# A change to a kernel

A Trainium2 kernel in Tile. Each change is traced through the code before it is run; then its result is given, and at the end why.

## The inputs

From the reference program:

~~~python
D_MODEL = 1024
BATCH = 1
SEQ = 2048
DEPTH = 1
MLSTM_HEADS = 4
MLSTM_HEAD_DIM = 128
MLSTM_WIDTH = MLSTM_HEADS * MLSTM_HEAD_DIM
MLSTM_CHUNK = 128
N_GATES = 4 * MLSTM_HEADS
MLA_HEADS = 4
QK_NOPE = 128
QK_ROPE = 64
V_HEAD = 128
Q_LORA = 256
KV_LORA = 128
MLA_WIDTH = MLA_HEADS * V_HEAD
Q_BLOCK = 128
ROPE_THETA = 10000.0
D_MIX = MLSTM_WIDTH + MLA_WIDTH
OFF_Q = 0
OFF_K = OFF_Q + MLSTM_WIDTH
OFF_V = OFF_K + MLSTM_WIDTH
OFF_O = OFF_V + MLSTM_WIDTH
OFF_G = OFF_O + MLSTM_WIDTH
OFF_CQ = OFF_G + N_GATES
OFF_CKV = OFF_CQ + Q_LORA
OFF_KR = OFF_CKV + KV_LORA
IN_COLS = OFF_KR + QK_ROPE
D_FF = 2816
CONV_WIDTH = 3
PLE_DIM = 256
EPS = 1e-6
kernel_name = 'hybrid_mlstm_mla_convffn_block'
_drawn_inputs = setup_inputs
def setup_inputs(seed: int = 0) -> dict:
    key = jax.random.key(seed)
    ks = jax.random.split(key, 24)
    f32 = jnp.float32
    def nrm(k, shape, scale):
        return jax.random.normal(k, shape, f32) * scale
    def gain(k, shape):
        return 1.0 + 0.02 * jax.random.normal(k, shape, f32)
    gate_i = nrm(ks[4], (DEPTH, 2, MLSTM_HEADS), 0.1)
    gate_f = jnp.linspace(3.0, 6.0, MLSTM_HEADS, dtype=f32) + nrm(ks[5], (DEPTH, 2, MLSTM_HEADS), 0.1)
    b_gates = jnp.stack([gate_i, gate_f], axis=2).reshape(DEPTH, N_GATES)
    return {
        'x': nrm(ks[0], (BATCH, SEQ, D_MODEL), 1.0),
        'p': nrm(ks[1], (DEPTH, BATCH, SEQ, PLE_DIM), 1.0),
        'ln_mix_g': gain(ks[2], (DEPTH, D_MODEL)),
        'w_in': nrm(ks[3], (DEPTH, D_MODEL, IN_COLS), D_MODEL ** -0.5),
        'b_gates': b_gates,
        'conv_qk_w': nrm(ks[6], (DEPTH, CONV_WIDTH, 2 * MLSTM_WIDTH), CONV_WIDTH ** -0.5),
        'conv_qk_b': nrm(ks[7], (DEPTH, 2 * MLSTM_WIDTH), 0.02),
        'mlstm_norm_g': gain(ks[8], (DEPTH, MLSTM_WIDTH)),
        'q_norm_g': gain(ks[9], (DEPTH, Q_LORA)),
        'w_uq': nrm(ks[10], (DEPTH, Q_LORA, MLA_HEADS * (QK_NOPE + QK_ROPE)), Q_LORA ** -0.5),
        'kv_norm_g': gain(ks[11], (DEPTH, KV_LORA)),
        'w_ukv': nrm(ks[12], (DEPTH, KV_LORA, MLA_HEADS * (QK_NOPE + V_HEAD)), KV_LORA ** -0.5),
        'w_out': nrm(ks[13], (DEPTH, D_MIX, D_MODEL), D_MIX ** -0.5),
        'ln_ffn_g': gain(ks[14], (DEPTH, D_MODEL)),
        'w_up': nrm(ks[15], (DEPTH, D_MODEL, 2 * D_FF), D_MODEL ** -0.5),
        'conv_ffn_w': nrm(ks[16], (DEPTH, CONV_WIDTH, 2 * D_FF), CONV_WIDTH ** -0.5),
        'conv_ffn_b': nrm(ks[17], (DEPTH, 2 * D_FF), 0.02),
        'w_down': nrm(ks[18], (DEPTH, D_FF, D_MODEL), D_FF ** -0.5),
        'ple_norm_g': gain(ks[19], (DEPTH, D_MODEL)),
        'w_ple_gate': nrm(ks[20], (DEPTH, D_MODEL, D_MODEL), D_MODEL ** -0.5),
        'w_ple_proj': nrm(ks[21], (DEPTH, PLE_DIM, D_MODEL), PLE_DIM ** -0.5),
        'ple_post_g': gain(ks[22], (DEPTH, D_MODEL)),
        'final_g': gain(ks[23], (D_MODEL,)),
    }
def setup_inputs(seed=0):
    import zlib
    import numpy as np
    out = dict(_drawn_inputs(seed))
    spreads = {}
    factors = {'ln_mix_g': 4.211,
     'conv_qk_b': 64.0,
     'mlstm_norm_g': 31.963,
     'q_norm_g': 8.0,
     'kv_norm_g': 8.0,
     'ln_ffn_g': 4.344,
     'conv_ffn_b': 4.432,
     'ple_norm_g': 64.0,
     'ple_post_g': 56.512,
     'final_g': 8.462}
    for name, (base, spread) in spreads.items():
        noise = np.random.default_rng([zlib.crc32(name.encode()), seed]).standard_normal(out[name].shape)
        drawn = base * np.exp(spread * noise) if base else spread * noise
        out[name] = __import__('jax').numpy.asarray(drawn.astype(out[name].dtype))
    for name, factor in factors.items():
        out[name] = (out[name] * factor).astype(out[name].dtype)
    return out
~~~

## The kernel

This version passes the check below. Parts that the changes do not touch are left out, as marked.

~~~python
# ... lines 1 to 4 stand in the diff
from concourse import mybir
from concourse.masks import make_identity
from concourse._compat import with_exitstack
F32 = mybir.dt.float32
F32R = mybir.dt.float32r
BF16 = mybir.dt.bfloat16
AF = mybir.ActivationFunctionType
ALU = mybir.AluOpType
# ... lines 13 to 15 left out
P = 128
S = 2048
D = 1024
KT = D // P
NT = S // P
NH = 4
W_IN_COLS = 2512
OFF_K = 512
OFF_V = 1024
OFF_O = 1536
OFF_R = 2048
NREST = W_IN_COLS - OFF_R
# ... lines 28 to 31 left out
SB = 512
# ... lines 33 to 36 left out
def pause(n):
    for _ in range(n):
        yield
def _f(ap):
    return ap.bitcast(F32)
def _rot(kind, idx):
    idx = list(idx)
    i = 0
    while True:
        yield f"{kind}{idx[i % len(idx)]}"
        i += 1
class Block:
    def __init__(self, ctx, tc, d):
        self.ctx, self.tc, self.nc, self.d = ctx, tc, tc.nc, d
        nc = self.nc
        self.px = ctx.enter_context(tc.tile_pool(name="px", bufs=1))
        self.pw = ctx.enter_context(tc.tile_pool(name="pw", bufs=1))
        self.cst = ctx.enter_context(tc.tile_pool(name="cst", bufs=1))
        self.sm1 = ctx.enter_context(tc.tile_pool(name="sm1", bufs=1))
        self.smp = ctx.enter_context(tc.tile_pool(name="smp", bufs=12))
        self.place = ctx.enter_context(tc.tile_pool(name="place", bufs=1))
        self.dram = ctx.enter_context(tc.tile_pool(name="dram", bufs=1, space=DRAM))
        self.ident = self.cst.tile([P, P], F32, name="ident")
        make_identity(nc, self.ident)
        self.nhalf = self.cst.tile([P, 8], F32, name="nhalf")
        nc.vector.memset(self.nhalf, -0.5)
        self.gt = self.cst.tile([P, 16, 16], F32, name="gt")
        dt = self.dram.tile
        self.qk_d = dt([NT, P, 8, P], F32, name="qk_d")
        self.v_d = dt([NT, P, 512], F32, name="v_d")
        self.o_d = dt([NT, P, 512], F32, name="o_d")
# ... lines 68 to 73 stand in the diff
        self.row_d = dt([P, 2, P], F32, name="row_d")
        self.r_d = dt([S], F32, name="r_d")
        self.y_d = dt([NT, P, 8, P], F32, name="y_d")
        self.h1_d = dt([NT, P, D], F32, name="h1_d")
        self.x2_d = dt([P, KT, S], F32, name="x2_d")
        self.t_d = dt([2, 4, P, 4, 512], F32, name="t_d")
# ... lines 80 to 82 left out
    def at(self, tag, shape, dt=F32, name=None):
        pool = {"x": self.px, "w": self.pw}.get(tag[0], self.place)
        return pool.tile(shape, dt, name=name or f"pl_{tag}", tag=tag)
# ... lines 86 to 88 left out
    def split(self, src, hi, lo, act=True, sub=None):
        nc = self.nc
        if act:
            nc.scalar.copy(hi, src)
        else:
            nc.vector.tensor_copy(hi, src)
        (sub or nc.vector).tensor_tensor(lo, src, _f(hi), op=ALU.subtract)
    def split_g(self, src, g, hi, lo):
        nc = self.nc
        nc.scalar.activation(hi, src, AF.Copy, scale=g)
        nc.vector.scalar_tensor_tensor(lo, src, g, _f(hi), op0=ALU.mult, op1=ALU.subtract)
    def mm3(self, out, lh, ll, rh, rl, first, last, more=False):
        mm = lambda *a, **k: self.nc.tensor.matmul(*a, **k, skip_group_check=more)
        mm(out, ll, rh, start=first, stop=False)
        mm(out, lh, rl, start=False, stop=False)
        mm(out, lh, rh, start=False, stop=last)
# ... lines 105 to 111 left out
    def row_bcast(self, tile_, ap, n):
        self.nc.sync.dma_start(tile_, ap.unsqueeze(0).broadcast_to([P, n]))
        return tile_
    def run(self, out):
        def pools(es, side, *names):
            for n, b in names:
                setattr(self, "p" + n, es.enter_context(self.tc.tile_pool(
                    name=n, bufs=b, space=PSUM, side=side, reuse_waits="tile")))
# ... lines 120 to 137 left out
    def bank(self, shape=None, name="bk"):
        return self.psc.tile(shape or [P, 512], F32, name=name, tag="sc")
    def tbank(self, shape=None, name="tb"):
        return self.ptr.tile(shape or [P, 4, P], F32, name=name, tag="tr")
    def in_proj(self):
        nc, d = self.nc, self.d
        xh = [[self.at(f"x{4 * c + 2 * f}", [P, 4, 512], F32R, f"xh{c}{f}") for f in range(2)] for c in range(4)]
        xl = [[self.at(f"x{4 * c + 2 * f + 1}", [P, 4, 512], F32R, f"xl{c}{f}") for f in range(2)] for c in range(4)]
        wrot, rrot, trot, srot = _rot("w", range(9)), _rot("w", range(9, 13)), _rot("t", range(4)), _rot("s", range(3))
        w_in = d["w_in"][0].rearrange("(a b p) c -> a p b c", b=2, p=P)
        def load_w(c0, n, before=None):
            out, raws = [], []
            def load(k2):
                raw = self.at(next(rrot), [P, 2, 512], name="wraw")
                nc.sync.dma_start(raw[:, :, :n], w_in[k2, :, :, c0:c0 + n])
                raws.append(raw)
            if before:
                for k2 in range(3):
                    load(k2)
                before()
            for k2 in range(KT // 2):
                if k2 == len(raws):
                    load(k2)
                raw = raws[k2]
                for b in range(2):
                    w = self.at(next(wrot), [P, 2, 512], F32R, "wsp")
                    self.split_g(raw[:, b, :n], gcol[:, 2 * k2 + b:2 * k2 + b + 1], w[:, 0, :n], w[:, 1, :n])
                    out.append(w)
            return out
# ... lines 167 to 194 left out
        def rest(st):
            ps = nat(st, ws, NREST)
            rx = rcol[:, st:st + 1]
            for i, o in ((0, st), (8, NT - 1 - st)):
                nc.vector.scalar_tensor_tensor(self.gt[:, i:i + 8, o], ps[:, i:i + 8], rx, bg[:, i:i + 8],
# ... lines 200 to 202 left out
            sc = self.at(next(srot), [P, 6, 32], name="sc6")
# ... lines 204 to 222 left out
            return nn
        def turn_rest(st, nn):
# ... lines 225 to 231 stand in the diff
        nc.sync.dma_start(gcol, d["g_turned"])
        rcol = self.cst.tile([P, NT], F32, name="rcol")
# ... lines 234 to 241 left out
        ws = load_w(OFF_R, NREST, lambda: split_x(0, xq[0]))
        ssq_x(0, xq.pop(0))
        for st in range(NT + LAG_X):
            if st + 1 < NT:
                xq[st + 1] = load_x(st + 1)
            if st == 0:
                gn = self.at("t5", [P, 384], name="gn")
                self.row_bcast(gn[:, 0:256], d["q_norm_g"][0], 256)
                self.row_bcast(gn[:, 256:384], d["kv_norm_g"][0], 128)
                bg = self.row_bcast(self.cst.tile([P, 16], F32, name="bg"), d["b_gates"][0], 16)
# ... lines 252 to 258 left out
        ws = load_w(OFF_V, 512)
        for st in range(NT):
            ps = nat(st, ws, 512)
            if st < LAG_R:
                turn_rest(NT - LAG_R + st, nq.pop(NT - LAG_R + st))
            t = self.at(next(trot), [P, 512], name="vo")
            nc.vector.tensor_scalar(t, ps, rcol[:, st:st + 1], None, op0=ALU.mult)
            nc.sync.dma_start(self.v_d[st], t)
        ws = load_w(OFF_O, 512)
        go = self.row_bcast(self.at("t6", [P, 512], name="go"), d["mlstm_norm_g"][0], 512)
        for st in range(NT):
            ps = nat(st, ws, 512)
            t = self.at(next(trot), [P, 512], name="vo")
# ... lines 272 to 274 left out
        cw = self.at("w13", [32, P], name="cw")
        nc.sync.dma_start(cw[0:24], d["conv_qk_w"][0].rearrange("t (j p) -> (t j) p", p=P))
        nc.sync.dma_start(cw[24:32], d["conv_qk_b"][0].rearrange("(j p) -> j p", p=P))
        pc = self.tbank([P, 32])
        nc.tensor.transpose(pc, cw, self.ident[:32, :32])
# ... lines 280 to 286 stand in the diff
            nc.sync.dma_start(raw, d["w_in"][0, :, j * P:(j + 1) * P].rearrange("(k p) c -> p k c", p=P))
            out = []
            for f in range(2):
                w = self.at(next(wrot), [P, 4, 2, P], F32R, "wqk")
                for k in range(4):
                    kt = 4 * f + k
                    self.split_g(raw[:, kt], gcol[:, kt:kt + 1], w[:, k, 0], w[:, k, 1])
# ... lines 294 to 308 stand in the diff
                                               op0=ALU.mult, op1=ALU.add)
# ... lines 310 to 360 stand in the diff
        pool, tag = ((self.ptr, "tr"), (self.ppv, "pv"), (self.ptr, "tr"), (self.pml, "ml"))[self.ng % 4]
        return pool.tile(shape or [P, 512], F32, name=name, tag=tag)
    def load_kr(self):
        raws = []
        for c in range(2):
            raws.append(self.at(("w5", "w7")[c], [P, 1024], name="krr"))
            self.nc.sync.dma_start(raws[c], self.rest_d[:, 3, c * 1024:(c + 1) * 1024])
        return raws
    def split_kr(self, raws):
        self.kr2, self.krl = [self.at(f"x{14 + i}", [P, S], F32R, f"kr{i}") for i in range(2)]
        for c in range(4):
            sl = slice(c * 512, (c + 1) * 512)
            self.split(raws[c // 2][:, (c % 2) * 512:(c % 2) * 512 + 512], self.kr2[:, sl], self.krl[:, sl])
    def load_kv(self, i, place):
        raw = self.at(place, [P, 1024], name="kvr")
        hs = slice((i % 2) * 1024, (i % 2) * 1024 + 1024)
        self.nc.sync.dma_start(raw, self.vv_d.rearrange("p k c -> p (k c)")[:, hs] if i // 2 else self.rest_d[:, 2, hs])
        return raw
    def split_kv(self, raws, quarters):
        for i in quarters:
            a = i // 2
            if i % 2 == 0:
                t = [self.at(f"x{12 - 2 * a + b}", [P, S], F32R, f"kv{a}{b}") for b in range(2)]
                if a:
                    self.vh, self.vl = t
                else:
                    self.kh, self.kl = t
# ... lines 388 to 395 stand in the diff
        uq = self.at("w3", [P, NH, 256], name="uqt")
        nc.sync.dma_start(uq, d["w_uq_turned"])
        uk, uv = [self.at(("t4", "t5")[i], [P, NH, P], name="ukvt") for i in range(2)]
        for i, t in enumerate((uk, uv)):
            nc.sync.dma_start(t, d["w_ukv_turned"][:, i])
        self.wqr = []
        for kt in range(2):
            r = self.at(("w13", "w4")[kt], [P, 768], name="wqr")
            nc.sync.dma_start(r, d["w_uq"][0, kt * P:(kt + 1) * P, :])
            self.wqr.append(r)
        def load(h):
            r = self.at("w8", [P, D], name="wor")
            nc.sync.dma_start(r, d["w_out"][0, 512 + h * P:512 + (h + 1) * P, :])
            return r
        raw = load(0)
        yield from pause(3)
        for kt in range(2):
            ps = self.gbank([P, NH, P])
            for h in range(NH):
                mm(ps[:, h], uq[:, h, kt * P:(kt + 1) * P], uk[:, h], start=True, stop=True)
            nc.scalar.copy(self.wqr[kt].rearrange("p (h c) -> p h c", h=NH)[:, :, 0:P], ps)
            yield
        for h in range(NH):
            wh, wl = [self.at(t, [P, D], F32R, "woa") for t in ("w5", "w7")]
            self.split(raw, wh, wl)
            if h + 1 < NH:
                raw = load(h + 1)
            us = self.at(f"s{h % 2}", [P, 2, P], F32R, "uvs")
            self.split(uv[:, h], us[:, 0], us[:, 1])
# ... lines 425 to 433 left out
    def q_up(self):
        nc, d = self.nc, self.d
        wq = []
        for kt in range(2):
# ... lines 438 to 445 left out
        raw = load(0)
        for _ in range(3):
            yield
        for c in range(8):
            sl = slice(c * 256, (c + 1) * 256)
# ... lines 451 to 461 left out
            for t in range(2):
# ... lines 463 to 482 left out
                for i in range(2):
                    h = 2 * t + i
                    ws = slice(h * 192, h * 192 + P)
# ... lines 486 to 498 left out
    def gates(self):
        nc = self.nc
        gt = self.gt.rearrange("p (r f h) c -> p r f h c", r=2, f=2)
# ... lines 502 to 505 left out
        slots = iter([m[:, i] for m in mem for i in range(m.shape[1])])
# ... lines 507 to 532 left out
        pt = pbank()
# ... lines 534 to 556 left out
        pt = self.pml.tile([P, 2, 16], F32, name="gps", tag="ml")
        nc.tensor.matmul(pt, sel, mg, start=True, stop=True)
# ... lines 559 to 566 left out
        pt = self.pml.tile([P, 16], F32, name="gps", tag="ml")
# ... lines 568 to 571 left out
        pt = pbank()
# ... lines 573 to 597 left out
        pt = pbank()
        nc.tensor.transpose(pt, sb, self.ident)
        V.tensor_copy(cols["s"], pt)
    def mlstm(self):
        nc = self.nc
        mm = nc.tensor.matmul
        hc = lambda n, r, j: self.cols[n].rearrange("p (r c h) -> p r c h", r=2, h=NH)[:, r, j]
        mbank = lambda s: self.pml.tile(s, F32, name="mb", tag="ml")
        def load_v(c):
            v1 = self.at(f"t{c % 2}", [P, NH, 129], name="v1")
            nc.sync.dma_start(v1[:, :, 0:P], self.v_d[c].rearrange("p (h e) -> p h e", h=NH))
            nc.vector.memset(v1[:, :, P:129], 1.0)
            return v1
        def turn_k(kn, kT):
            pk = mbank([P, NH, P])
            for h in range(NH):
                nc.tensor.transpose(pk[:, h, :], kT[:, h, :], self.ident)
            nc.scalar.copy(kn, pk)
        def state(r, j, kk, v1, old, new):
            kn, kw = kk[:, 0], kk[:, 1]
            nc.vector.scalar_tensor_tensor(kw, kn, KSCALE, hc("w", r, j).unsqueeze(2).broadcast_to([P, NH, P]),
                                           op0=ALU.mult, op1=ALU.mult)
            yield from pause(3)
            for hp in range(2):
                ps = mbank([P, 2, 256])
                for i in range(2):
                    h = hp * 2 + i
                    mm(ps[:, i, 0:129], kw[:, h, :], v1[:, h, :], start=True, stop=True)
# ... lines 626 to 629 left out
                                                   op0=ALU.mult, op1=ALU.add)
                yield from pause(2)
# ... lines 632 to 641 stand in the diff
            yield
            new = self.at(f"t{4 + (c - 1) % 2}", [P, NH, 129], name="cb")
            yield from state(1, NT - 1 - c, kk, v1, cb, new)
# ... lines 645 to 648 left out
        for c in range(NT):
            qk = self.at(f"w{5 + c % 2}", [P, 8, P], name="qk")
            nc.sync.dma_start(qk, self.qk_d[c])
            v1 = load_v(c)
# ... lines 653 to 655 left out
            for r in range(2):
# ... lines 657 to 659 left out
                nc.sync.dma_start(rw.rearrange("p h a t -> p (h a t)"), rsrc.unsqueeze(0).broadcast_to([P, D]))
                rows.append(rw)
            og = self.at("t6", [P, 512], name="og")
            nc.sync.dma_start(og, self.o_d[c])
            if c < NT - 1:
                kk = self.at("w12", [P, 2, NH, P], name="kk")
# ... lines 666 to 669 left out
            mk2 = self.at("w9", [P, 2, NH, P], name="mk")
# ... lines 671 to 692 left out
            for r in range(2):
                j = c if r == 0 else NT - 1 - c
                for hp in range(2):
# ... lines 696 to 712 left out
                    yield from pause(3)
            if c < NT - 1:
                cn = self.at(f"t{2 + (c + 1) % 2}", [P, NH, 129], name="cf")
                yield from state(0, c, kk, v1, cf, cn)
# ... lines 717 to 724 left out
            yield from pause(4)
            pt = mbank([P, NH, P])
            for h in range(NH):
                nc.tensor.transpose(pt[:, h, :], hh[:, h, :], self.ident)
# ... lines 729 to 740 stand in the diff
            qv[h, pr] = q
        def split_q(h, pr):
            q = qv[h, pr]
            self.split(_f(q[:, 2]), q[:, 0], q[:, 1])
        class Tile:
            pass
        def score_bank(s, kb):
            h, qt = s.h, s.qt
            q = qv[h, qt // 2]
            o = (qt % 2) * P
            ks = slice(kb * 512, (kb + 1) * 512)
            ps = self.bank()
            mm(ps, q[:, 1, o:o + P], kh[:, ks], start=True, stop=False)
            mm(ps, q[:, 3, o:o + P], self.krl[:, ks], start=False, stop=False)
            mm(ps, q[:, 0, o:o + P], kl[:, ks], start=False, stop=False)
            mm(ps, q[:, 3, o:o + P], self.kr2[:, ks], start=False, stop=False)
            mm(ps, q[:, 0, o:o + P], kh[:, ks], start=False, stop=True)
            nc.vector.tensor_reduce(s.mx[:, kb:kb + 1], ps, axis=AX.X, op=ALU.max)
            s.banks.append(ps)
        def start(h, qt):
            s = Tile()
            s.h, s.qt, s.banks, s.p = h, qt, [], []
            s.mx = self.stat(4, "mx")
            return s
        def soft(s):
            s.nm = self.stat(1, "nm")
            nc.vector.tensor_reduce(s.nm, s.mx, axis=AX.X, op=ALU.max)
            nc.vector.tensor_scalar(s.nm, s.nm, -ASCALE, None, op0=ALU.mult)
            s.rs = self.stat(4, "rs")
        def expo(s, kb):
            if kb % 2 == 0:
                s.pe = self.at(next(prot), [P, 2, 512], name="pe")
            nc.scalar.activation(s.pe[:, kb % 2], s.banks[kb], AF.Exp, bias=s.nm, scale=ASCALE,
# ... lines 774 to 782 stand in the diff
                pts.append(self.at(next(ptrot), [P, 2, 4, 256], F32R, "pt"))
            t = self.tbank()
            for j in range(4):
                nc.tensor.transpose(t[:, j, :], s.p[kb][:, j * P:(j + 1) * P], self.ident)
            self.split(t, pts[kb][:, 0, :, o:o + P], pts[kb][:, 1, :, o:o + P])
        def pv(w, half):
            h, pr, pts = w.h, w.pr, w.pts
            if half == 0:
                w.ps = self.ppv.tile([P, 256], F32, name="ppv", tag="pv")
            vh, vl = self.vh, self.vl
            for kb in (2 * half, 2 * half + 1):
                for j in range(4):
                    kt = kb * 4 + j
                    ks = slice(kt * P, (kt + 1) * P)
# ... lines 797 to 814 stand in the diff
            due[0] += rate
            if due[0] >= 1:
# ... lines 817 to 835 stand in the diff
                load_q(seq[i + 3][0], seq[i + 3][1] // 2)
            nxt = start(*seq[i + 1]) if i + 1 < len(seq) else None
            if qt % 2 == 0 and i + 2 < len(seq):
                split_q(seq[i + 2][0], seq[i + 2][1] // 2)
            if nxt is None:
                self.ps0 = self.pml.tile([P, 512], F32, name="wo0", tag="ml")
                self.out_mm(self.ps0, self.y0, range(4), slice(0, 512))
            for op in order:
                if op == ".":
                    pump()
                elif op[0] == "s" and nxt:
                    score_bank(nxt, int(op[1]))
                elif op[0] == "t":
                    transp(cur, int(op[1]), pts)
                elif op == "X" and nxt:
# ... lines 851 to 857 stand in the diff
                    pend.h, pend.pr, pend.pts = h, qt // 2, pts
                    pv(pend, 0)
                elif op == "V" and pend is not None:
                    pv(pend, 1)
            if qt % 2:
# ... lines 863 to 868 stand in the diff
        nc = self.nc
        ssq = self.stat(1, "nt_s")
# ... lines 871 to 873 left out
    def transpose_out(self, xn, otag, dst, two=True):
        nc = self.nc
        if two:
            pt = self.two([P, KT, P], "nt_p")
            pt = (pt[:, 0:4], pt[:, 4:8])
        else:
            pt = (self.tbank(), self.tbank())
        xo = self.at(otag, [P, KT, P], name="nt_o")
        for f in range(2):
            for j in range(4):
                kt = f * 4 + j
                nc.tensor.transpose(pt[f][:, j, :], xn[:, kt * P:(kt + 1) * P], self.ident)
            nc.scalar.copy(xo[:, f * 4:f * 4 + 4], pt[f])
        nc.sync.dma_start(dst, xo)
    def load_wo(self, k):
        nc = self.nc
        raw = self.at("w13" if k < 4 else ("w13", "w12")[k % 2], [P, D], name="wor")
        nc.sync.dma_start(raw, self.d["w_out"][0, k * P:(k + 1) * P, :] if k < 4 else self.wo_d[k - 4])
        w = self.at(f"x{k}", [P, 2, D], F32R, f"wo{k}")
        self.split(raw, w[:, 0], w[:, 1])
        self.wo.append(w)
# ... lines 895 to 900 stand in the diff
            return y[:, :, 0:4], y[:, :, 4:8]
        ys = []
        for f in range(2):
            ys.append(self.at(("w4", "w9")[f], [P, 2, 4, P], F32R, "yhl"))
            self.split(yr[:, 4 * f:4 * f + 4], ys[f][:, 0], ys[f][:, 1])
        return ys
    def out_mm(self, ps, y, ks, fs):
        for k in ks:
            w = self.wo[k]
            yk = y[k // 4][:, :, k % 4]
            self.mm3(ps, yk[:, 0], yk[:, 1], w[:, 0, fs], w[:, 1, fs], k == 0, k == KT - 1)
    def out_proj(self):
# ... lines 913 to 917 left out
        for k in range(4, KT):
            self.load_wo(k)
# ... lines 920 to 927 stand in the diff
            if c == 5:
                self.load_taps()
            if c == 8:
# ... lines 931 to 940 stand in the diff
                self.up_prep(0)
                self.up_load(1)
            for hf in range(2):
                fs = slice(hf * 512, (hf + 1) * 512)
                begun = c == 0 and hf == 0
                ps = self.ps0 if begun else self.bank()
                self.out_mm(ps, y, range(4 if begun else 0, KT), fs)
# ... lines 948 to 953 left out
            y, xt = nxt
# ... lines 955 to 963 left out
    def ffn_taps(self):
# ... lines 965 to 968 left out
        for a, cw in enumerate(self.cw):
            pc = self.tbank([P, nct])
            nc.tensor.transpose(pc, cw, self.ident[:nct, :nct])
            nc.vector.tensor_copy(self.taps[:, a, :], pc)
    OPX = {"B11": (8, 9), "T1": (12, 13), "T2": (14, 15), "B21": (0, 1), "T3": (2, 3), "T4": (4, 5), "B22": (6, 7)}
    PAIRS = (("w3", "w4"), ("x10",), ("w5", "w6"), ("x11",), ("w8", "w9"))
# ... lines 975 to 980 stand in the diff
                kt, o = k + i // 2 * 4, t0 + i % 2 * SB
                r.append(self.at(f"t{i}", [P, SB], name="tsum"))
# ... lines 983 to 1004 stand in the diff
                o = b * 2 * SB + (int(n[2]) - 1) * SB
                src = self.x2_d[:, (int(n[1]) - 1) * 4 + k, o:o + SB]
            self.nc.sync.dma_start(raw, src)
            self.split(raw, hi[:, k], lo[:, k])
            yield
    def up_load(self, i):
        nc = self.nc
        b, c = divmod(i, NC2)
        w = lambda half, k0, k1: self.d["w_up"][0, k0 * P:k1 * P, (half * NC2 + c) * P:(half * NC2 + c + 1) * P].rearrange(
            "(k p) c -> p k c", p=P)
        tags = ("w12", "w13", "w0", "w1")
        self.raw = getattr(self, "raw", {})
        if b == 0:
            g, v = [self.at(t, [P, KT, P], name="fwr") for t in tags[i % 2 * 2:i % 2 * 2 + 2]]
            nc.sync.dma_start(g, w(0, 0, KT))
            nc.sync.dma_start(v, w(1, 0, KT))
            self.raw[i] = g, v
            return
        g = self.at(tags[0], [P, KT, P], name="fwr")
        nc.sync.dma_start(g, w(0, 0, KT))
        v = self.at(tags[1], [P, 4, P], name="fwr")
        nc.sync.dma_start(v, w(1, 4, KT))
# ... lines 1027 to 1029 left out
        self.raw[i] = g, v, sv, sg
    def up_pair(self, src):
        self.npair = getattr(self, "npair", -1) + 1
        tags = self.PAIRS[self.npair % 5]
        if len(tags) == 1:
            t = self.at(tags[0], [P, 2, D], F32R, "fw2")
            hi, lo = t[:, 0], t[:, 1]
        else:
            hi, lo = [self.at(t, [P, D], F32R, "fw1") for t in tags]
        self.split(src, hi, lo)
        return [(hi[:, o:o + SB], lo[:, o:o + SB]) for o in (0, SB)]
    def up_prep(self, i):
# ... lines 1042 to 1044 left out
        raw = self.raw.pop(i)
# ... lines 1046 to 1054 left out
        else:
            sv, sg = flat(raw[1]), g
            lo, hi = slice(0, SB), slice(SB, D)
# ... lines 1058 to 1070 left out
    def up(self):
# ... lines 1072 to 1074 left out
        T = slice(0, SB), slice(SB, 2 * SB)
        class Pair:
            pass
        def prod(out, w, x, more=False):
            wh, wl = w
            xh, xl = self.xop[x]
# ... lines 1081 to 1091 left out
        def conv(s):
            b, c = divmod(s.i, NC2)
            ts = []
            for half, u in enumerate((s.ug, s.uv)):
                ct = half * NC2 + c
                if b:
                    nc.vector.tensor_copy(u[:, 0:2], edge[:, ct])
                else:
                    nc.vector.memset(u[:, 0:2], 0.0)
                t = self.at(("w7", "w11")[half], [P, 2 * SB], name="fgv")
                nc.scalar.activation(t, u[:, 0:2 * SB], AF.Identity, bias=taps[:, 3, ct:ct + 1], scale=taps[:, 0, ct:ct + 1])
                for tap in (1, 2):
                    nc.vector.scalar_tensor_tensor(t, u[:, tap:tap + 2 * SB], taps[:, tap, ct:ct + 1], t,
                                                   op0=ALU.mult, op1=ALU.add)
                nc.scalar.copy(edge[:, ct], u[:, 2 * SB:2 * SB + 2])
                if half == 0:
                    nc.scalar.activation(t, t, AF.Silu)
                ts.append(t)
            tt(ts[1], ts[1], ts[0], op=ALU.mult)
            if b:
                nc.sync.dma_start(self.hid_d[c, :, 2 * SB - 1:4 * SB - 1], ts[1])
            else:
                nc.sync.dma_start(self.hid_d[c, :, 0:2 * SB - 1], ts[1][:, 1:])
        def turn(s, f):
# ... lines 1116 to 1119 left out
            for j in range(4):
                kt = f * 4 + j
# ... lines 1122 to 1126 left out
        sums = self.sums(1)
        for i in range(n):
            b, c = divmod(i, NC2)
            first, last = i == 0, i == NC2 - 1
# ... lines 1131 to 1151 left out
            prod(s.y, s.ops["S2"], "T2")
            s.ug = self.at(f"u{i % 2}", [P, 2 * SB + 2], name="ug")
            tt(s.ug[:, 2 + SB:2 + 2 * SB], s.p1, s.y, op=ALU.add)
            if first:
                load(0, "T3")
            if last:
                load(1, "T2")
# ... lines 1159 to 1163 left out
            nc.scalar.copy(s.ug[:, 2:2 + SB], x)
# ... lines 1165 to 1168 left out
            if prev:
                conv(prev)
            prod(s.y, s.ops["S3"], "T3", True)
            s.uv = self.at("u2", [P, 2 * SB + 2], name="uv")
            tt(s.uv[:, 2 + SB:2 + 2 * SB], s.p1, s.y, op=ALU.add)
            tt(s.uv[:, 2 + SB:2 + 2 * SB], s.uv[:, 2 + SB:2 + 2 * SB], s.z, op=ALU.add)
            if first:
                load(0, "T4")
                load(0, "B22")
            if last:
                load(1, "T3")
# ... lines 1180 to 1185 stand in the diff
        e = self.cst.tile([P, 2, nct], F32, name="elast")
        self.hl = self.cst.tile([P, NC2], F32, name="hlast")
        tt(e[:, 0], edge[:, :, 0], taps[:, 0], op=ALU.mult)
        tt(e[:, 1], edge[:, :, 1], taps[:, 1], op=ALU.mult)
        tt(e[:, 0], e[:, 0], taps[:, 3], op=ALU.add)
        tt(e[:, 0], e[:, 0], e[:, 1], op=ALU.add)
# ... lines 1192 to 1202 stand in the diff
            nc.sync.dma_start(raw[:, :, :m], self.hid_d[2 * j:2 * j + 2, :, b * SB:b * SB + m].rearrange("c p t -> p c t"))
            if m < SB:
                for i in range(2):
                    nc.vector.tensor_copy(raw[:, i, m:SB], self.hl[:, 2 * j + i:2 * j + i + 1])
# ... lines 1207 to 1218 stand in the diff
            hid.append(load_hid(0, j))
        for b in range(nb):
            last = b == nb - 1
# ... lines 1222 to 1228 stand in the diff
                if c == NC2 // 2:
# ... lines 1230 to 1236 stand in the diff
                for t in range(SB // P):
                    ts = slice(t * P, (t + 1) * P)
                    for hf in range(2):
                        fs = slice(hf * 512, (hf + 1) * 512)
                        self.mm3(acc[t][:, fs], h[:, 0, ts], h[:, 1, ts], w[:, 0, fs], w[:, 1, fs], c == 0, c == NC2 - 1)
                if c % 2 and not last:
                    nxt.append(load_hid(b + 1, c // 2))
            hid, nxt = nxt, []
# ... lines 1245 to 1248 left out
        for _ in ple:
            pass
    def ple(self, out):
        nc, d = self.nc, self.d
        def load_w(src, k, place):
            raw = self.at(next(self.rrot), [P, D], name="pwr")
            nc.sync.dma_start(raw, src[k * P:(k + 1) * P, :])
            w = self.at(f"x{place}", [P, 2, D], F32R, "pw")
            self.split(raw, w[:, 0], w[:, 1])
            return w
        def prep_p(st):
# ... lines 1260 to 1262 left out
            self.split(pt, ph[:, 0], ph[:, 1])
# ... lines 1264 to 1273 left out
        def turn_x(st, xn):
            x = self.at(f"x{14 + st % 2}", [P, 2, D], F32R, "x3s")
            pt = self.two([P, KT, P], "nt_p")
            for f in range(2):
                for j in range(4):
                    kt = f * 4 + j
# ... lines 1280 to 1298 left out
        for st in range(NT):
# ... lines 1300 to 1311 left out
            gt = self.at(("w8", "w9")[e], [P, D], name="gate")
# ... lines 1313 to 1373 left out
~~~

## The check

Each version is built for the chip and then run in the instruction-level simulator with its race detector on. The run must end, and the outputs must be finite and agree with the reference within bounds. A version can fail by a data race, a semaphore race, a deadlock, NaN or inf, wrong values, a read of memory that it has not written, or a refusal by the build. The simulator fills memory that was never written with NaN and refuses most reads of bytes that still belong to an earlier tile. Tile gives a tile its slot at its first write; tiles of one tag take their slots in the order in which the code first writes them, while other ready work may be reordered; a deadlock over slots is found when the kernel is built.

## Change 1, to the kernel above

~~~diff
--- before.py
+++ after.py
@@ -1,4 +1,5 @@
 from contextlib import ExitStack
+import itertools
 from itertools import chain
 import concourse.bass as bass
 import concourse.tile as tile
@@ -68,6 +69,7 @@
         self.rest_d = dt([P, 4, S], F32, name="rest_d")
         self.q_d = dt([NH, 8, P, 2, 256], F32, name="q_d")
         self.vv_d = dt([P, NT, P], F32, name="vv_d")
+        self.ri_d = dt([NT, NH, P], F32, name="ri_d")
         self.wo_d = dt([NH, P, D], F32, name="wo_d")
         self.cb_d = dt([NT, P, NH, 129], F32, name="cb_d")
         self.kn_d = dt([NT, P, NH, P], F32, name="kn_d")
@@ -225,7 +227,7 @@
             pt = self.ppv.tile([P, 4, P], F32, name="rtp", tag="pv")
             for j in range(4):
                 nc.tensor.transpose(pt[:, j, :], nn[:, j * P:(j + 1) * P], self.ident)
-            rt = self.at("t6", [P, 4, P], name="rt")
+            rt = self.at(f"u{st % 2}", [P, 4, P], name="rt")
             nc.scalar.copy(rt, pt)
             nc.sync.dma_start(self.rest_d[:, :, st * P:(st + 1) * P], rt)
         gcol = self.cst.tile([P, KT], F32, name="gcol")
@@ -280,7 +282,7 @@
         cwt = self.cst.tile([P, 4, 8], F32, name="cwt")
         nc.vector.tensor_copy(cwt.rearrange("p a b -> p (a b)"), pc)
         H = S // 2
-        side, due = chain(self.absorb(), self.gates(), self.q_up()), 0.0
+        side = chain(self.absorb(), self.gates(), self.q_up())
         urot, wrot = _rot("u", (0, 1, 2)), _rot("w", (6, 9, 10, 11))
         def load_qk(j):
             raw = self.at("w12", [P, KT, P], name="wraw")
@@ -294,15 +296,35 @@
                 out.append(w)
             return out
         rrow = [self.row_bcast(self.at(f"w{i}", [P, H], name="rrow"), self.r_d[i * H:(i + 1) * H], H) for i in range(2)]
-        def pump(due):
-            due += 1.17
-            while due >= 1:
+        due = [0.0]
+        def pump():
+            due[0] += 1.26
+            while due[0] >= 1:
                 next(side, None)
-                due -= 1
-            return due
-        def conv(j, u, c):
+                due[0] -= 1
+        def block(j, c, bank):
+            ws, h = wqk[j], c // 2
+            if (j, h) not in us:
+                u = us[j, h] = self.at(next(urot), [P, H + 2], name="u")
+                e = h * (H + 1)
+                nc.vector.memset(u[:, e:e + 1], 0.0)
+            ps = bank()
+            for kt in range(KT):
+                f, k = divmod(kt, 4)
+                self.mm3(ps, ws[f][:, k, 0], ws[f][:, k, 1], xh[c][f][:, k, :], xl[c][f][:, k, :],
+                         kt == 0, kt == KT - 1)
+                if kt % 2 and kt < KT - 1:
+                    pump()
+            o = (c % 2) * 512
+            nc.vector.tensor_tensor(us[j, h][:, 1 + o:513 + o], ps, rrow[h][:, o:o + 512], op=ALU.mult)
+            if c in (1, 2) and (j, 1 - h) in us:
+                u = us[j, 0], us[j, 1]
+                nc.vector.tensor_copy(u[1][:, 0:1], u[0][:, H:H + 1])
+                nc.vector.tensor_copy(u[0][:, H + 1:H + 2], u[1][:, 1:2])
+            pump()
+        def conv(j, c):
             t = self.at(next(trot), [P, 512], name="ct")
-            uu, o = u[c // 2], (c % 2) * 512
+            uu, o = us[j, c // 2], (c % 2) * 512
             nc.scalar.activation(t, uu[:, o:o + 512], AF.Identity, bias=cwt[:, 3, j:j + 1], scale=cwt[:, 0, j:j + 1])
             for tap in (1, 2):
                 nc.vector.scalar_tensor_tensor(t, uu[:, o + tap:o + tap + 512], cwt[:, tap, j:j + 1], t,
@@ -310,51 +332,48 @@
             nc.scalar.activation(t, t, AF.Silu)
             nc.sync.dma_start(self.qk_d[4 * c:4 * c + 4, :, j, :].rearrange("c p t -> p c t"),
                               t.rearrange("p (c t) -> p c t", t=P))
+        us, wqk = {}, {0: load_qk(0)}
         with self.tc.manual_schedule(engines={mybir.EngineType.PE}):
-            nxt = load_qk(0)
-            for j in range(8):
-                ws = nxt
-                if j < 7:
-                    nxt = load_qk(j + 1)
-                else:
-                    kr = self.load_kr()
-                    kv = [self.load_kv(i, w) for i, w in enumerate(("w8", "w13", "w9", "w12"))]
-                u = [self.at(next(urot), [P, H + 2], name="u") for _ in range(2)]
-                nc.vector.memset(u[0][:, 0:1], 0.0)
-                nc.vector.memset(u[1][:, H + 1:H + 2], 0.0)
-                order = range(4) if j < 7 else (3, 2, 1, 0)
-                for c in order:
-                    ps = self.bank()
-                    for kt in range(KT):
-                        f, k = divmod(kt, 4)
-                        self.mm3(ps, ws[f][:, k, 0], ws[f][:, k, 1], xh[c][f][:, k, :], xl[c][f][:, k, :],
-                                 kt == 0, kt == KT - 1)
-                        if kt % 2 and kt < KT - 1:
-                            due = pump(due)
-                    o = (c % 2) * 512
-                    nc.vector.tensor_tensor(u[c // 2][:, 1 + o:513 + o], ps, rrow[c // 2][:, o:o + 512], op=ALU.mult)
-                    if c == 1:
-                        nc.vector.tensor_copy(u[1][:, 0:1], u[0][:, H:H + 1])
-                    if c == 2:
-                        nc.vector.tensor_copy(u[0][:, H + 1:H + 2], u[1][:, 1:2])
-                    due = pump(due)
-                    if c != order[0] and (j < 7 or c > 0):
-                        conv(j, u, c - 1 if j < 7 else c + 1)
-                    if j == 7 and c == 3:
-                        self.split_kr(kr)
-                    if j == 7 and c == 2:
-                        for _ in self.split_kv(kv, range(2)):
-                            pass
-                if j < 7:
-                    conv(j, u, 3)
-        for _ in side:
-            pass
+            for j in range(6):
+                wqk[j + 1] = load_qk(j + 1)
+                for c in range(4):
+                    block(j, c, self.bank)
+                    if c:
+                        conv(j, c - 1)
+                conv(j, 3)
+            block(6, 3, self.bank)
+            wqk[7] = load_qk(7)
+            block(6, 2, self.bank)
+            for _ in side:
+                pass
+            kr = self.load_kr()
+            keys = [self.load_kv(i, w) for i, w in enumerate(("w8", "w13"))]
+            block(7, 3, self.bank)
+            conv(6, 3)
+            self.split_kr(kr)
+            block(7, 2, self.bank)
+            self.split_kv(keys, range(2))
+            block(6, 1, self.bank)
+            conv(6, 2)
+            conv(7, 3)
+            att = self.attend_begin()
+            next(att)
+            vals = [self.load_kv(2 + i, w) for i, w in enumerate(("w5", "w7"))]
+            block(6, 0, self.bank)
+            conv(6, 1)
+            conv(6, 0)
+            next(att)
+            block(7, 1, self.gbank)
+            conv(7, 2)
+            next(att)
+            block(7, 0, self.gbank)
+            conv(7, 1)
+            conv(7, 0)
         def tail():
-            for c in (1, 0):
-                conv(7, u, c)
+            for i in range(2):
+                self.split_kv(vals, (2 + i,))
                 yield
-            yield from pause(4)
-            yield from self.split_kv(kv, range(2, 4))
+            yield from pause(6)
         return tail()
     def gbank(self, shape=None, name="gb"):
         self.ng = getattr(self, "ng", -1) + 1
@@ -388,8 +407,7 @@
             hi, lo = (self.vh, self.vl) if a else (self.kh, self.kl)
             for e in range(2):
                 sl = slice((i % 2) * 1024 + e * 512, (i % 2) * 1024 + e * 512 + 512)
-                self.split(raws[i][:, e * 512:e * 512 + 512], hi[:, sl], lo[:, sl])
-                yield
+                self.split(raws[i % 2][:, e * 512:e * 512 + 512], hi[:, sl], lo[:, sl])
     def absorb(self):
         nc, d = self.nc, self.d
         mm = nc.tensor.matmul
@@ -632,10 +650,14 @@
         cb = self.at(f"t{4 + (NT - 1) % 2}", [P, NH, 129], name="cb")
         nc.vector.memset(cb, 0.0)
         nc.sync.dma_start(self.cb_d[NT - 1], cb)
-        for c in range(NT - 1, 0, -1):
+        def load_k(c):
             kT = self.at(f"w{5 + c % 2}", [P, NH, P], name="kTb")
             nc.sync.dma_start(kT, self.qk_d[c, :, 4:8, :])
-            v1 = load_v(c)
+            return kT, load_v(c)
+        nxt = load_k(NT - 1)
+        yield from pause(5)
+        for c in range(NT - 1, 0, -1):
+            kT, v1 = nxt if c == NT - 1 else load_k(c)
             kk = self.at(("w9", "w12")[c % 2], [P, 2, NH, P], name="kk")
             turn_k(kk[:, 0], kT)
             nc.sync.dma_start(self.kn_d[c], kk[:, 0])
@@ -729,12 +751,11 @@
             nc.scalar.copy(hy[:, 1], pt)
             nc.sync.dma_start(self.y_d[c, :, 0:4, :], hy[:, 1])
             yield
-    def attend(self, side):
+    def attend_begin(self):
         nc = self.nc
         mm = nc.tensor.matmul
-        prot, ptrot = _rot("w", (0, 1, 2)), _rot("x", (8, 9, 4, 5, 6, 7))
-        kh, kl, qv = self.kh, self.kl, {}
-        self.wo = []
+        prot, kh, kl, qv = _rot("w", (2, 1, 0)), self.kh, self.kl, {}
+        rsums = self.gt.rearrange("p a b -> p (a b)")
         def load_q(h, pr):
             q = self.at(f"w{4 - pr % 2}", [P, 4, 256], F32R, "q_t")
             nc.sync.dma_start(_f(q[:, 2:4]), self.q_d[h, pr])
@@ -774,9 +795,32 @@
                                  accum_out=s.rs[:, kb:kb + 1])
             s.p.append(s.pe[:, kb % 2])
             if kb == 3:
-                ri = rsums[:, s.h * NT + s.qt:s.h * NT + s.qt + 1]
+                ri = rsums[:, s.qt * NH + s.h:s.qt * NH + s.h + 1]
                 nc.vector.tensor_reduce(ri, s.rs, axis=AX.X, op=ALU.add)
                 nc.vector.reciprocal(ri, ri)
+        self.steps = load_q, split_q, score_bank, start, soft, expo
+        load_q(0, 0)
+        load_q(0, 1)
+        split_q(0, 0)
+        yield
+        self.first = cur = start(0, 0)
+        for kb in range(4):
+            score_bank(cur, kb)
+        soft(cur)
+        for kb in range(2):
+            expo(cur, kb)
+        yield
+        for kb in range(2, 4):
+            expo(cur, kb)
+        yield
+    def attend(self, side):
+        nc = self.nc
+        mm = nc.tensor.matmul
+        load_q, split_q, score_bank, start, soft, expo = self.steps
+        rsums = self.gt.rearrange("p a b -> p (a b)")
+        ptrot = chain(itertools.islice(_rot("x", (8, 9, 4, 5, 6, 7, 0, 1, 2, 3)), 100), _rot("x", (8, 9, 4, 5, 6, 7)))
+        class Tile:
+            pass
         def transp(s, kb, pts):
             o = (s.qt % 2) * P
             if s.qt % 2 == 0:
@@ -797,18 +841,12 @@
                     self.mm3(w.ps, vh[:, ks], vl[:, ks], pts[kb][:, 0, j, :], pts[kb][:, 1, j, :],
                              kt == 0, kt == NT - 1)
             if half == 1:
-                pb = self.tbank([P, 2, P])
-                for i in range(2):
-                    k = h * NT + 2 * pr + i
-                    nc.tensor.transpose(pb[:, i, :], rsums[:, k:k + 1].broadcast_to([P, P]), self.ident)
                 rb = self.at(f"s{pr % 3}", [P, 2, P], name="ya")
-                nc.scalar.copy(rb, pb)
-                nc.vector.tensor_tensor(rb, rb, w.ps.rearrange("p (a t) -> p a t", a=2), op=ALU.mult)
+                nc.scalar.copy(rb, w.ps.rearrange("p (a t) -> p a t", a=2))
                 for i in range(2):
                     nc.sync.dma_start(self.y_d[2 * pr + i, :, 4 + h, :], rb[:, i])
         seq = [(h, qt) for h in range(NH) for qt in range(NT)]
         order = "s0 E1 . s1 E2 . . t0 . s2 . E3 . t1 . s3 . . X e0 t2 . . t3 V . .".split()
-        first = [o for o in order if o[0] == 'e']
         rate = SIDE / (len(seq) * order.count("."))
         due = [0.0]
         def pump():
@@ -817,19 +855,19 @@
                 next(side, None)
                 due[0] -= 1
         rsums = self.gt.rearrange("p a b -> p (a b)")
-        load_q(0, 0)
-        split_q(0, 0)
-        load_q(0, 1)
-        cur = start(*seq[0])
-        for kb in range(4):
-            score_bank(cur, kb)
-        soft(cur)
-        for o in first:
-            expo(cur, int(o[1]))
+        def sums(half):
+            pt = self.tbank([NH * 8, P])
+            nc.tensor.transpose(pt, rsums[:, half * NH * 8:(half + 1) * NH * 8], self.ident)
+            o = self.at("u2", [NH * 8, P], name="ri")
+            nc.scalar.copy(o, pt)
+            nc.sync.dma_start(self.ri_d[half * 8:half * 8 + 8].rearrange("c h t -> (c h) t"), o)
+        cur, self.wo = self.first, []
         pts, pend = [], None
         for i, (h, qt) in enumerate(seq):
             if h == NH - 1 and qt in (4, 6, 8, 10):
                 self.load_wo(qt // 2 - 2)
+            if h == NH - 1 and qt == 9:
+                sums(0)
             if i == len(seq) - 2:
                 self.y0 = self.load_y(0)
             if qt % 2 == 1 and i + 3 < len(seq):
@@ -851,7 +889,7 @@
                     soft(nxt)
                 elif op[0] == "e" and nxt:
                     expo(nxt, int(op[1]))
-                elif op[0] == "E":
+                elif op[0] == "E" and i:
                     expo(cur, int(op[1]))
                 elif op == "V" and qt % 2:
                     pend = Tile()
@@ -863,6 +901,7 @@
                 pts = []
             cur = nxt
         pv(pend, 1)
+        sums(1)
         for _ in side:
             pass
     def norm_load(self, h, g, ssq_junk):
@@ -895,6 +934,9 @@
     def load_y(self, c):
         yr = self.at(f"w{5 + c % 2}", [P, 8, P], name="yr")
         self.nc.sync.dma_start(yr, self.y_d[c])
+        rb = self.row_bcast(self.at(f"u{c % 2}", [P, 512], name="rb"), self.ri_d[c].rearrange("h t -> (h t)"), 512)
+        ya = yr[:, 4:8].rearrange("p h t -> p (h t)")
+        self.nc.vector.tensor_tensor(ya, ya, rb, op=ALU.mult)
         if c:
             y = self.at(f"x{10 + c % 2}", [P, 2, 8, P], F32R, "yhl")
             self.split(yr, y[:, 0], y[:, 1])
@@ -920,8 +962,8 @@
         y, xt = self.y0, load_x(0)
         g2 = self.row_bcast(self.at("w10", [P, D], name="g2"), d["ln_ffn_g"][0], D)
         prev = None
-        self.orot = _rot("t", (4, 5)), _rot("t", range(6))
-        sums, b11 = self.sums(0), self.load_op(0, "B11")
+        self.orot = _rot("t", range(6))
+        sums = self.sums(0)
         for c in range(NT):
             if c + 1 < NT:
                 nxt = self.load_y(c + 1), load_x(c + 1)
@@ -931,10 +973,6 @@
                 self.ffn_taps()
             if 9 <= c < 13:
                 next(sums)
-                next(b11)
-            if c in (13, 14):
-                for _ in self.load_op(0, f"T{c - 12}"):
-                    pass
             if c == 12:
                 self.up_load(0)
             if c == 14:
@@ -975,6 +1013,8 @@
     def sums(self, b):
         nc = self.nc
         t0 = b * 2 * SB
+        if not b:
+            self.xop = {n: self.op_places(n) for n in ("B11", "T1", "T2")}
         for k in range(4):
             r = []
             for i in range(4):
@@ -983,22 +1023,26 @@
                 nc.sync.dma_start(r[i], self.x2_d[:, kt, o:o + SB])
             b11, b12, b21, b22 = r
             tt = nc.vector.tensor_tensor
+            put = lambda n, t: self.split(t, self.xop[n][0][:, k], self.xop[n][1][:, k])
+            if not b:
+                put("B11", b11)
             tt(b12, b12, b11, op=ALU.subtract)
             tt(b22, b22, b12, op=ALU.subtract)
             tt(b11, b22, b11, op=ALU.subtract)
             tt(b21, b21, b22, op=ALU.subtract)
+            if not b:
+                put("T1", b12)
+                put("T2", b22)
             for i, t in enumerate((b12, b22, b11, b21)):
-                nc.sync.dma_start(self.t_d[b, i, :, k], t)
+                if b or i > 1:
+                    nc.sync.dma_start(self.t_d[b, i, :, k], t)
             yield
+    def op_places(self, n):
+        return [self.at(f"x{x}", [P, 4, SB], F32R, f"op{e}") for x, e in zip(self.OPX[n], "hl")]
     def load_op(self, b, n):
-        hi, lo = [self.at(f"x{x}", [P, 4, SB], F32R, f"op{e}") for x, e in zip(self.OPX[n], "hl")]
-        if b:
-            self.xop[n] = hi, lo
-        else:
-            self.__dict__.setdefault("xop", {})[n] = hi, lo
-        rot = self.orot[b or n != "B11"]
+        hi, lo = self.xop[n] = self.op_places(n)
         for k in range(4):
-            raw = self.at(next(rot), [P, SB], name="opr")
+            raw = self.at(next(self.orot), [P, SB], name="opr")
             if n[0] == "T":
                 src = self.t_d[b, int(n[1]) - 1, :, k]
             else:
@@ -1180,6 +1224,8 @@
             if c in (6, 9, 12, 15) and b == 0:
                 next(sums)
             prev = s
+        self.wdown = self.down_weights()
+        self.wd0 = [self.wdown(c) for c in range(2)]
         rest(prev)
         conv(prev)
         nct = 2 * NC2
@@ -1192,11 +1238,19 @@
         nc.scalar.activation(e[:, 1, 0:NC2], e[:, 0, 0:NC2], AF.Silu)
         tt(self.hl, e[:, 1, 0:NC2], e[:, 0, NC2:nct], op=ALU.mult)
     HID = (8, 9, 12, 0, 1, 2, 3, 4, 5, 6, 7)
+    def down_weights(self):
+        self.wdrot, self.rrot = _rot("x", (14, 15, 13, 10, 11)), _rot("w", (0, 1))
+        def load_w(c):
+            raw = self.at(next(self.rrot), [P, D], name="fwr")
+            self.nc.sync.dma_start(raw, self.d["w_down"][0, c * P:(c + 1) * P, :])
+            w = self.at(next(self.wdrot), [P, 2, D], F32R, "fw")
+            self.split(raw, w[:, 0], w[:, 1])
+            return w
+        return load_w
     def down(self, out):
         nc, d = self.nc, self.d
         nb = S // SB
-        wrot, rrot, hrot = _rot("x", (14, 15, 13, 10, 11)), _rot("w", (0, 1)), _rot("w", (12, 2, 3))
-        self.rrot = rrot
+        load_w, hrot = self.wdown, _rot("w", (12, 2, 3))
         def load_hid(b, j):
             raw = self.at(next(hrot), [P, 2, SB], name="hraw")
             m = SB - 1 if b == nb - 1 else SB
@@ -1207,12 +1261,6 @@
             h = self.at(f"x{self.HID[j]}", [P, 2, 2, SB], F32R, "hid")
             self.split(raw, h[:, 0], h[:, 1])
             return h
-        def load_w(c):
-            raw = self.at(next(rrot), [P, D], name="fwr")
-            nc.sync.dma_start(raw, d["w_down"][0, c * P:(c + 1) * P, :])
-            w = self.at(next(wrot), [P, 2, D], F32R, "fw")
-            self.split(raw, w[:, 0], w[:, 1])
-            return w
         self.g3 = self.row_bcast(self.at("w10", [P, D], name="g3"), d["ple_norm_g"][0], D)
         hid, nxt = [], []
         for j in range(NC2 // 2):
@@ -1222,7 +1270,7 @@
             if last:
                 ple = self.ple(out)
                 next(ple)
-                wrot = _rot("x", (13, 10, 11))
+                self.wdrot = _rot("x", (13, 10, 11))
             acc = [self.two([P, D], "facc") for _ in range(SB // P)]
             h1s = []
             for c in range(NC2):
@@ -1230,7 +1278,7 @@
                     for t, tag in enumerate(("w6", "w8", "w7", "w9")):
                         h1s.append(self.at(tag, [P, D], name="fh1"))
                         nc.sync.dma_start(h1s[t], self.h1_d[b * (SB // P) + t])
-                w = load_w(c)
+                w = self.wd0[c] if b == 0 and c < 2 else load_w(c)
                 if last and 11 <= c < 21:
                     next(ple)
                 h = hid[c // 2][:, :, c % 2]
~~~

### Trace

1. Hunks in order.
   - `itertools` import.
   - New DRAM `ri_d` [16,4,128].
   - `rt` moves from tag `t6` to `u0`/`u1`.
   - Pump rate 1.17 to 1.26; the q/k projection is recast as `block`/`conv`, with `us` and `wqk` dictionaries and a new block order.
   - `split_kv` is no longer a generator.
   - mLSTM prefetches one key tile and adds five pauses.
   - `attend` is split into `attend_begin` and `attend`, with a new `ptrot`.
   - The reciprocal sums go through `ri_d` into `load_y`.
   - `sums` writes B11/T1/T2 directly into x tags.
   - Two w_down tiles are loaded before the last `rest`.

2. Are the convolution borders right when blocks run backwards? The u tile has 1026 columns and `e = h * (H + 1)` zeroes column 0 or 1025.
   - j=0: at c=1 `(0,1)` is absent from `us`, so no copy. At c=2 both halves exist: u1 column 0 takes u0 column 1024 (token 1023, from c=1) and u0 column 1025 takes u1 column 1 (token 1024, just written). Then `conv(0,1)` reads columns 512..1025, all filled.
   - j=6 runs 3,2,1,0. At c=2 `(6,0)` is absent; at c=1 the copies happen. `conv(6,3)` follows `block(6,2)`, `conv(6,2)` follows `block(6,1)`, and conv 1 and 0 follow `block(6,0)`. Every read column has a writer; j=7 follows the same pattern.

3. Does the three-tag u rotation overwrite a live tile? Allocation index is 2j+h through j=5. Then (6,1) is 12, u0; (7,1) is 13, u1; (6,0) is 14, u2; (7,0) is 15, u0. The last takes u0 at `block(7, 1, self.gbank)`. The last readers of (6,1) are the border copies in `block(6,1)` and `conv(6, 2)`, both earlier in the code. Before that, u0 held (4,1), u1 held (5,0) and u2 held (5,1), all finished in the loop.

4. Weights: `wrot` has four tags, two per j. `wqk[7]` takes the pair of j=5, whose blocks are all written before it. The raw tile goes through w12 and is split at once.

5. Are the xh/xl places overwritten early? `split_kr` writes x14/x15 and `split_kv(keys)` x12/x13, the places of c=3, last read by `block(7, 3)`. Values take x10/x11 (c=2), after `block(7, 2)`. The pt tiles on x8, x9, x4..x7, x0..x3 come only in `attend`, after `block(7, 0)`. No overlap.

6. `rrow` lies in w0/w1 until the last blocks, and `pe` now rotates `(2, 1, 0)`. Tile 0 takes w2 at kb 0 and w1 at kb 2. `rrow[1]` on w1 was last read by `block(7, 2)`. w0 is first taken by `e0` in `attend`, after `block(7, 0)` read `rrow[0]`. The reversed rotation closes this.

7. PSUM while tile 0 holds its score banks: `block(6, 0, self.bank)` precedes the scores, and the two later blocks use `self.gbank`, whose banks come from tr, pv and ml. The side generator is already drained, so nothing else holds those. A later `pump()` calls `next(side, None)`, which is harmless.

8. `split_kv`: keys i=0,1 and values i=2,3 index `raws[i % 2]`, so `vals[0]` and `vals[1]`. `self.vh` must exist before `pv` at qt=1. The tail does one value half per pump, and 24 dots precede that `V`, so any rate above about 0.09 gives it in time. `kh` is bound at the first `next(att)`, after `split_kv(keys, range(2))`.

9. First tile in `attend`: all four expos are done and `E` is skipped for i=0 by `and i`. Tile 1 starts with `e0`, then `E1..E3` at i=1. Four probabilities per tile hold.

10. `ptrot`: four tags per pair, 100 from the ten-tag rotation, so pairs 0..24. Pair 24 takes items 96..99, which are x0..x3, and its second `pv` half is at h=3, qt=2. `load_wo(0)` writes x0 at qt=4. Pair 25 then uses x8, x9, x4, x5; pair 23 used x4..x7 and ended at h=3, qt=0. Pair 26 uses x6..x9, where x8/x9 are the first two of pair 25, read in its first half. No tag is retaken too early.

11. Normalisation: column is `s.qt * NH + s.h`, 64 in all. `sums(0)` turns columns 0..31 (qt 0..7) at h=3, qt=9, when qt 8 is already complete. The transpose of [128,32] gives [32,128] in rows (c h), as `ri_d` expects. `load_y(0)` at the next-to-last tile reads `ri_d[0]`, already written; `sums(1)` precedes out_proj. `ya` has free order (h t), matching the broadcast. Every y tile goes through `load_y`, so each is scaled once. gt is free because gates is drained before `expo` writes it.

12. `sums`: B11 is split before `tt(b11, b22, b11...)` overwrites it; T1 takes b12 and T2 takes b22 after their final updates, matching t_d order (b12, b22, b11, b21). t_d[0,0..1] is no longer written; the printed block-0 loads are T3, T4 and B22, and the T2 load is for block 1, where `if b` writes it. The four `next(sums)` at c=9..12 finish all four k.

13. Early w_down: x14/x15 held T2, whose `prod` occurs in the loop; the printed `load(1, "T2")` directly after that `prod` implies that the deferred `rest` does not need T2. w0/w1 are raw up-weight places, taken by `up_prep`. `rest` itself is left out.

14. Could the side work run past its room? The tail had 2+4+4 yields and now has 2+6; mLSTM gains 5, a net of +3. SIDE and the ml pool depth are left out. `ps0` takes an ml bank on the last tile, and `load_y(0)` takes u0, so a late mLSTM step could wait in a circle. Nothing printed shows such exhaustion.

15. Weighing: every new read traced has an earlier writer and every retaken tag traced in steps 3 to 13 has earlier last readers. The riskiest access is the reuse of x0..x3 by pt, closed by `itertools.islice(..., 100)`. The remaining doubt is the unseen side budget and unseen u-tag users, which would show as a deadlock at build. The forecast is a pass.

Verdict before the run: it passes the check (chance of passing: 77 in 100).

### Result

The version passed the check.

## Why change 1 passed

A near version deadlocked:

~~~text
DeadlockException: Deadlock detected!
Tile wor_12097 (needed by I-12098, InstDMACopy from kernel.py::930) is waiting for a slot of tag 'w13' of pool 'pw' (bufs=1); all of that tag's slots are held by wor_11801.
Tile cb_12809 (needed by I-12810, InstDMACopy from kernel.py::676) is waiting for a slot of tag 't5' of pool 'place' (bufs=1); all of that tag's slots are held by cb_11944.
Tile v1_12806 (needed by I-12807, InstDMACopy from kernel.py::626) is waiting for a slot of tag 't1' of pool 'place' (bufs=1); all of that tag's slots are held by v1_11941.
[cut]
~~~

From that version to this one:

~~~diff
--- before.py
+++ after.py
@@ -819,5 +819,5 @@
         load_q, split_q, score_bank, start, soft, expo = self.steps
         rsums = self.gt.rearrange("p a b -> p (a b)")
-        ptrot = chain(itertools.islice(_rot("x", (8, 9, 4, 5, 6, 7, 0, 1, 2, 3)), 110), _rot("x", (8, 9, 4, 5, 6, 7)))
+        ptrot = chain(itertools.islice(_rot("x", (8, 9, 4, 5, 6, 7, 0, 1, 2, 3)), 100), _rot("x", (8, 9, 4, 5, 6, 7)))
         class Tile:
             pass
~~~

The tightest place is the sharing of x0 to x3 between `pts` and the output weights. Each pair of query tiles draws four tags. With `100`, pair 24 (h=3, qt 0 and 1) takes items 96 to 99, which are x0 to x3; its last `pv` falls at qt=2. `load_wo(0)` first writes x0 at qt=4. Pairs 25 to 31 then draw only x4 to x9.

With `110`, pair 26 (h=3, qt 4 and 5) draws items 104 to 107: x6, x7, x0, x1. `load_wo(0)` has already written x0 at the top of qt=4, and `wo0` is read until `out_proj`. The pt tile of `t2` therefore waits for a release that comes after attention, while attention needs that pt tile.

The part of the message that is shown prints neither x0 nor `pt`. Likely `wor_11801` is the raw tile of `load_wo(1)`, whose split waits for x1, held by pair 26's last pt tile; `wor_12097` is then that of `load_wo(2)`. The `cb` and `v1` waits are likely the mLSTM side work stalled with it.

The deciding rule is that tiles of one tag take the slot in the order of first writes, with `bufs=1` in `px`; the line that makes `self.px` shows the single slot, and the section on the check states the order. The earlier kernel's rotation held only x4 to x9.

On a chip. No chip run of this version is shown, and a pass in the simulator leaves that open.

The trace in hindsight. The forecast was right. Step 10 decided it: 100 items are 25 full pairs, pair 24 finishes at qt=2, and x0 is retaken at qt=4. Step 13 rested on left-out lines: the printed `b == 0` branch uses w0 and w1 as raw tags, but what block 1 and `rest` hold there is not printed, and the order after T2 was inferred. Step 14 left SIDE and the ml depth open; the pass settles that the three net extra yields cause no deadlock in the build.

To carry over. When a rotation borrows single-slot tags that a longer-lived tile takes over later, count the draws up to the hand-over and place the last borrower's final read before the new owner's first write in code order.
